# A change to a kernel

A Trainium2 kernel in raw Bass. Each change is traced through the code before it is run; then its result is given, and at the end why.

## The inputs

From the reference program:

~~~python
D_MODEL = 1024
BATCH = 1
SEQ = 512
DEPTH = 1
CHUNK = 128
RET_HEADS = 4
RET_DK = 128
RET_DV = 256
RET_QK_W = RET_HEADS * RET_DK
RET_V_W = RET_HEADS * RET_DV
SGU_GROUPS = 4
SGU_W = 1024
SGU_GW = SGU_W // SGU_GROUPS
D_FF = 2816
CONV_W = 3
ROPE_BASE = 10000.0
EPS = 1e-6
IN_SPLITS = (RET_QK_W, RET_QK_W, RET_V_W, RET_V_W, SGU_W, SGU_W, D_MODEL, D_MODEL)
IN_W = sum(IN_SPLITS)
HEAD_DIM = 64
A_HEADS = 8
A_KV_HEADS = 2
IDX_HEADS = 8
IDX_DIM = 64
TOPK_MAX = 256
B_HEADS = 8
B_KV_HEADS = 2
WINDOW = 128
Q_BLOCK = 128
D_FF_2 = 4 * D_MODEL
ROPE_THETA = 10000.0
RMS_EPS = 1e-6
LN_EPS = 1e-6
A_Q = A_HEADS * HEAD_DIM
A_KV = A_KV_HEADS * HEAD_DIM
IDX_Q = IDX_HEADS * IDX_DIM
B_Q = B_HEADS * HEAD_DIM
B_KV = B_KV_HEADS * HEAD_DIM
SPLIT_SIZES = (A_Q, A_KV, A_KV, IDX_Q, IDX_DIM, IDX_HEADS, B_Q, B_KV, B_KV, D_MODEL, D_MODEL)
D_IN = sum(SPLIT_SIZES)
_drawn_inputs = setup_inputs
def setup_inputs(seed=0):
    out = dict(first_inputs(seed))
    for name, value in second_inputs(seed + 1).items():
        if name != "x":
            out[name + "_2"] = value
    return out
def setup_inputs(seed=0):
    import zlib
    import numpy as np
    out = dict(_drawn_inputs(seed))
    spreads = {}
    factors = {'sgu_ln_b': 3.733,
     'b_spatial': 4.121,
     'conv_b': 3.042,
     'attn_norm_w_2': 8.0,
     'idx_k_norm_w_2': 8.0,
     'idx_k_norm_b_2': 8.0,
     'sinks_2': 41.012,
     'mlp_norm_w_2': 4.093,
     'final_norm_w_2': 8.05}
    for name, (base, spread) in spreads.items():
        noise = np.random.default_rng([zlib.crc32(name.encode()), seed]).standard_normal(out[name].shape)
        drawn = base * np.exp(spread * noise) if base else spread * noise
        out[name] = __import__('jax').numpy.asarray(drawn.astype(out[name].dtype))
    for name, factor in factors.items():
        out[name] = (out[name] * factor).astype(out[name].dtype)
    return out
~~~

## The kernel

This version passes the check below. Parts that the changes do not touch are left out, as marked.

~~~python
import concourse.bass as bass
from concourse import mybir
from contextlib import ExitStack
P = 128
D = 1024
S = 512
NT = S // P
KT = D // P
RET_H, RET_DK, RET_DV = 4, 128, 256
SGU_G = 4
FF = 2816
FB = FF // P
FF2 = 4096
HD = 64
HEADS, KV_HEADS = 8, 2
TOPK = min(256, S // 4)
EPS = 1e-6
# ... lines 18 to 33 left out
TILE = [0, 1, 2, 3, 3, 2, 1, 0]
# ... lines 35 to 43 left out
def attention_events():
    events = []
    for s in range(PAIRS + 7):
# ... lines 47 to 57 left out
        for n, at in enumerate(PARTS):
            if at == s:
                events.append(("part", n))
    return events
def has_ticket(kind, n):
    if kind == "part":
        return part_of(n)[2] == part_of(n)[3] - 1
    return kind != "values"
EVENTS = attention_events()
# ... lines 67 to 73 stand in the diff
           ("index1", 8), ("g_b_0", 1), ("index2", 8), ("g_b_1", 1), ("index3", 8), ("g_b_2", 1), ("b_T", 5),
           ("g_b_3", 5), ("a_q", 4), ("g_a", GA_IN), ("attention", len(TICKETED)), ("y_a", 8),
           ("out2", 8), ("h4", 8),
           ("up2_0", 16), ("down2_0", 8), ("up2_1", 16), ("down2_1", 8)]
UNITS = [("qkvg", 12), ("sv", 4), ("u", 4), ("a_ret", 4), ("y_ret", 4), ("a_sgu", 4), ("y_sgu", 4),
# ... lines 79 to 82 left out
    at, out = 0, {}
# ... lines 84 to 87 left out
T0, N_TICKETS = starts(TICKETS)
ROTATING, COLUMN_BANK, VALUES_BANK = 5, 5, 6
def banks():
    out, rotating = [], 0
    for t in range(N_TICKETS):
# ... lines 93 to 95 left out
        elif TICKETED[n][0] == "part":
            out.append(COLUMN_BANK)
        else:
            out.append(rotating % ROTATING)
            rotating += 1
    return out
# ... lines 102 to 108 stand in the diff
NEXT = {"out1": "up1", "down1": "kv_iq", "out2": "up2_0"}
def slot_tables():
    slot, free = {u: u % 2 for u in range(N_UNITS)}, {u: u for u in range(N_UNITS)}
    for phase, u in JOINT.items():
        slot[u], slot[u + 1] = (phase, 0), u % 2
        free[u], free[u + 1] = u - 1, u
        if phase in NEXT:
            slot[u + 2], slot[u + 3] = (u + 1) % 2, (phase, 1)
# ... lines 117 to 122 stand in the diff
    return T0["attention"] + TICKETED.index((kind, n))
def column_ticket(which, c):
    return event("part", next(n for n in range(len(PARTS)) if part_of(n)[:2] == (which, c) and has_ticket("part", n)))
B_KV = [T0["b_kv_0"], T0["b_kv_0"] + 1, T0["b_kv_1"], T0["b_kv_1"] + 1]
G_B = [T0["g_b_0"], T0["g_b_1"], T0["g_b_2"]] + [T0["g_b_3"] + n for n in range(5)]
G_A = [T0["g_a"] + c for c in range(GA_IN)] + [column_ticket(0, c) for c in range(GA_IN, KT)]
Y_B = [column_ticket(1, c) for c in range(KT)]
OTB_AT = 40
HI_AT = {1: U0["y_b"], GA_PARTS + 1: U0["y_b"] + 1, GA_PARTS + 9: U0["y_a"]}
def completion_order():
    order = list(range(N_TICKETS))
    for phase, h in (("out1", "h2"), ("down1", "h3"), ("out2", "h4")):
        o, h, k = T0[phase], T0[h], T0["kv_iq"]
        after = [o, o + 1, o + 2, o + 3, o + 4, h, h + 1, o + 5, o + 6, h + 2, h + 3, o + 7]
# ... lines 137 to 142 left out
class Count:
    def __init__(self, engine, sem):
        self.engine, self.sem, self.n = engine, sem, 0
    def up(self, instruction):
        instruction.then_inc(self.sem, 1)
        self.n += 1
    def wait(self):
        if self.n:
            self.engine.wait_ge(self.sem, self.n)
    def take(self, n=1):
        self.n += n
        self.engine.wait_ge(self.sem, self.n)
def two_blocks(nc: bass.Bass, a, out: bass.AP):
# ... lines 156 to 160 left out
    with ctx:
        BASE = (nc.sbuf_base + 31) // 32 * 32
        KB = 1024
        def at(name, shape, offset, dt=f32):
            return nc.alloc_sbuf_tensor_at(name, shape, dt, offset=int(BASE + offset))
        x = at("x", [P, NT, D], 0)
        hT_hi = at("hT_hi", [P, KT, S], 16 * KB, f32r)
        hT_lo = at("hT_lo", [P, KT, S], 32 * KB, f32r)
        h_added = at("h_added", [P, KT, S], 16 * KB)
        h_rows = at("h_rows", [P, KT, S], 32 * KB)
        raw = at("raw", [P, 2, UNIT], 48 * KB)
        w_hi = at("w_hi", [P, 2, UNIT], 64 * KB, f32r)
        w_lo = at("w_lo", [P, 2, UNIT], 80 * KB, f32r)
        gain = at("gain", [P, 2, D], 96 * KB)
        mask = at("mask", [P, NT, S], 96 * KB)
        small0 = 104 * KB
        ident = at("ident", [P, P], small0)
# ... lines 178 to 181 left out
        A = small0 + 3776 + 832
        eps = cells[:, 0:1]
        rms = cells[:, 160:168]
        rstd = cells[:, 168:176]
        sq = cells[:, 4:8]
# ... lines 187 to 196 left out
        silu_g = at("silu_g", [P, NT, D], A + 16 * KB)
        qk = at("qk", [P, 2, NT, S], A + 32 * KB)
# ... lines 199 to 203 left out
        decay = at("decay", [P, 3, STRIP], A + 80 * KB)
        o_stat = at("o_stat", [P, 88], A + int(92.5 * KB))
        sv_stat = at("sv_stat", [P, 72], A + 87 * KB)
        spatial_T = at("spatial_T", [P, SGU_G, P], A + int(90.5 * KB))
# ... lines 208 to 213 stand in the diff
        oT_hi = at("oT_hi", [P, KT, S], A, f32r)
        oT_lo = at("oT_lo", [P, KT, S], A + 16 * KB, f32r)
        yT_hi = at("yT_hi", [P, KT, S], A + 32 * KB, f32r)
# ... lines 217 to 265 left out
        out_rows = at("out_rows", [P, NT, D], A + 72 * KB)
# ... lines 267 to 274 left out
        ps = ctx.enter_context(nc.psum_tensor("ps", [P, 8, S], f32))
        def sem(name):
            return ctx.enter_context(nc.semaphore(name))
        x_loaded = [sem(f"x_loaded{t}") for t in range(NT)]
        tables_loaded = sem("tables_loaded")
        gains_loaded = sem("gains_loaded")
        raw_loaded = [sem(f"raw_loaded{s}") for s in range(2)]
# ... lines 282 to 288 stand in the diff
        dve_step = sem("dve_step")
        act_step = sem("act_step")
        eps_set = sem("eps_set")
# ... lines 292 to 298 left out
        ident_loaded = sem("ident_loaded")
# ... lines 300 to 305 left out
        qk_rotated = sem("qk_rotated")
# ... lines 307 to 333 left out
        out_made = sem("out_made")
        stored = sem("stored")
        def bank(t):
            return ps[:, BANK[t], :]
        def await_psum(engine, t, i=0):
            engine.wait_ge(psum_ready, i * 8 + (ORDER[t] + 1))
        def await_evacuated(engine, t, i=0):
            engine.wait_ge(evacuated[BANK[t]], i + (TURN[t] + 1))
        block = ctx.enter_context(nc.Block())
        @block.sync
        def _(sp):
            def load(u, src, k, i=0, per=0):
                if u >= 2 or per:
                    sp.wait_ge(unit_split, i * (2 * per) + 2 * (u - 1))
                if len(src.shape) == 4:
                    dst = raw[:, u % 2, :].rearrange("p (k h n) -> p k h n", k=k, h=2)
                    parts = [(dst[:, :, h, :], src[:, :, h, :]) for h in range(2)]
# ... lines 351 to 364 stand in the diff
                w = rows(name)
# ... lines 366 to 375 stand in the diff
                tables_loaded, 16)
            sp.dma_start(sink, a["sinks"][0, :].partition_broadcast(P)).then_inc(tables_loaded, 16)
            sp.dma_start(spatial[:, :, :], a["w_spatial"].rearrange("g p q -> p g q")).then_inc(tables_loaded, 16)
            sp.dma_start(conv_rows[:, 0:3, :], a["conv_w"].rearrange("t (j c) -> j t c", c=P)).then_inc(
                tables_loaded, 16)
            sp.dma_start(conv_rows[:, 3, :], a["conv_b"].rearrange("(j c) -> j c", c=P)).then_inc(tables_loaded, 16)
# ... lines 382 to 422 left out
            for phase, name in (("y_b", "w_branch_b"), ("y_a", "w_branch_a")):
                for j in range(2):
                    load(U0[phase] + j, rows(name)[:, :, j * 512:j * 512 + 512], 4)
            long("out2", "w_out2", 4)
            w_up2 = rows("w_up2")
            for half in range(2):
                with sp.Fori(0, 4) as i:
                    for j in range(2):
# ... lines 431 to 448 stand in the diff
                                            ALU.add).then_inc(unit_hi, 1)
# ... lines 450 to 459 stand in the diff
                if u % 2:
                    split(u)
                    u += 1
                with pool.Fori(0, (end - u) // 2) as i:
                    for s in range(2):
                        split(u + s, i)
                if (end - u) % 2:
# ... lines 467 to 473 stand in the diff
                split(u)
            split_all(U0["up1"] + 2, JOINT["down1"])
            for u in range(JOINT["down1"], U0["kv_iq"]):
                split(u)
# ... lines 478 to 491 left out
        def _(pe):
            h_in = Count(pe, h_made)
            def claim(t, i=0):
                if TURN[t]:
                    pe.wait_ge(evacuated[BANK[t]], i + TURN[t])
            def three(dst, a_hi, a_lo, b_hi, b_lo, start, stop):
                first = nc.tensor.matmul(dst, a_hi, b_hi, start=start, stop=False)
                nc.tensor.matmul(dst, a_hi, b_lo, start=False, stop=False)
                return first, nc.tensor.matmul(dst, a_lo, b_hi, start=False, stop=stop)
            def weights(u, k, n, i=0, per=0, wait=True):
                if wait:
                    pe.wait_ge(unit_split, i * (2 * per) + 2 * (u + 1))
                pair = slot_of(u + per)
                return [w[:, 0:k * n].rearrange("p (k n) -> p k n", k=k) for w in pair]
            def first_two_T(u, t, phase):
                for half in range(2):
                    for tt in (2 * half, 2 * half + 1):
                        await_h(phase, tt)
                    tok = slice(half * S // 2, (half + 1) * S // 2)
                    for c in range(4):
                        hi, lo = weights(u + c // 2, KT, 256, wait=half == 0 and c % 2 == 0)
# ... lines 513 to 516 left out
                        cc = slice(c % 2 * P, (c % 2 + 1) * P)
                        for kk in range(KT):
                            first, last = three(ps[:, BANK[t + c], tok], hi[:, kk, cc], lo[:, kk, cc],
                                                hT_hi[:, kk, tok], hT_lo[:, kk, tok], kk == 0, kk == KT - 1)
                            if half == 0 and c % 2 == 0 and kk == 0:
                                first.then_inc(unit_started, 1)
                        if half == 1:
                            last.then_inc(psum_ready, 1)
            def column(u, t, k, n, c, r_hi, r_lo, i=0, per=0, ready=None):
                hi, lo = weights(u, k, n, i, per, wait=c == 0)
                claim(t, i)
                for kk in range(k):
                    if ready:
                        ready(kk)
                    cc = slice(c * P, (c + 1) * P)
                    first, last = three(bank(t), hi[:, kk, cc], lo[:, kk, cc], r_hi[:, kk, :],
                                        r_lo[:, kk, :], kk == 0, kk == k - 1)
                    if c == 0 and kk == 0:
                        first.then_inc(unit_started, 1)
                last.then_inc(psum_ready, 1)
# ... lines 537 to 552 stand in the diff
                        claim(t + tt, i)
                    tok = slice(tt * P, (tt + 1) * P)
                    for kk in range(k):
                        first, last = three(ps[:, BANK[t + tt], 0:n], hT_hi[:, k0 + kk, tok],
                                            hT_lo[:, k0 + kk, tok], hi[:, kk, :], lo[:, kk, :],
                                            start and kk == 0, stop and kk == k - 1)
                        if tt == 0 and kk == 0:
                            first.then_inc(unit_started, 1)
                    if stop:
                        last.then_inc(psum_ready, 1)
            def unit_L(u, t, k0, l_hi, l_lo, start, stop, ready):
                hi, lo = weights(u, 2, D)
                for kk in range(2):
                    ready(k0 + kk)
                for tt in range(NT):
                    tok = slice(tt * P, (tt + 1) * P)
                    for half in range(2):
                        if start:
                            claim(t + 2 * tt + half)
                        for kk in range(2):
                            cc = slice(half * 512, half * 512 + 512)
                            first, last = three(bank(t + 2 * tt + half), l_hi[:, k0 + kk, tok],
                                                l_lo[:, k0 + kk, tok], hi[:, kk, cc], lo[:, kk, cc],
                                                start and kk == 0, stop and kk == 1)
                            if tt == 0 and half == 0 and kk == 0:
                                first.then_inc(unit_started, 1)
                        if stop:
                            last.then_inc(psum_ready, 1)
            def last_two_L(u, t, k0, l_hi, l_lo, ready, phase):
                both = [weights(u + j, 2, D, wait=j == 1) for j in range(2)]
                for kk in range(4):
                    ready(k0 + kk)
                for tt in range(NT):
                    tok = slice(tt * P, (tt + 1) * P)
                    for half in range(2):
                        cc = slice(half * 512, half * 512 + 512)
                        for kk in range(4):
                            hi, lo = both[kk // 2]
                            first, last = three(bank(t + 2 * tt + half), l_hi[:, k0 + kk, tok], l_lo[:, k0 + kk, tok],
                                                hi[:, kk % 2, cc], lo[:, kk % 2, cc], False, kk == 3)
                            if tt == 0 and half == 0 and kk % 2 == 0:
                                first.then_inc(unit_started, 1)
                        last.then_inc(psum_ready, 1)
# ... lines 596 to 605 left out
            def transposes(t, blocks, width=P):
                claim(t)
                for n, src in enumerate(blocks):
                    k = src.shape[0]
                    last = nc.tensor.transpose(ps[:, BANK[t], n * width:n * width + width], src, ident[0:k, 0:k])
                last.then_inc(psum_ready, 1)
            def h_transposes(phase, tt):
                h_in.take()
# ... lines 614 to 649 stand in the diff
            held = {}
            for kind, h in RETENTION:
                if kind == "scores":
                    for mb in range(NT):
                        claim(t)
                        nc.tensor.matmul(bank(t), kT[:, h, mb * P:(mb + 1) * P], qT[:, h, :],
# ... lines 656 to 658 left out
                else:
                    for mb in range(NT):
                        await_evacuated(pe, held[h, mb])
                    for pair in range(2):
                        claim(t)
                        for nn in range(2):
                            n0 = (2 * pair + nn) * P
                            for mb in range(NT):
                                last = nc.tensor.matmul(ps[:, BANK[t], nn * 256:nn * 256 + 256],
# ... lines 668 to 670 left out
                        last.then_inc(psum_ready, 1)
# ... lines 672 to 682 left out
            for c in range(KT):
                t = T0["mix"] + c
                claim(t)
                for n in range(NT):
                    last = nc.tensor.matmul(ps[:, BANK[t], n * P:(n + 1) * P], sv[:, n, c * P:(c + 1) * P],
                                            spatial_T[:, c // 2, :], start=True, stop=True)
                last.then_inc(psum_ready, 1)
            narrow("a_ret", hT_hi, hT_lo)
            for tt in range(NT):
                await_h("o_T", tt)
# ... lines 693 to 695 left out
            long("out1", 4, mT_hi, mT_lo, ready=lambda k: pe.wait_ge(lo_made, KT + k + 1), after="h2")
# ... lines 697 to 705 left out
            long("down1", FB // 2, f_hi, f_lo, ready=lambda k: pe.wait_ge(f_made, k + 1),
                 after="h3")
            def head_pairs(src, tt, t):
                transposes(t, [src[:, tt, r * P:(r + 1) * P] for r in range(4)])
            def await_tickets(base, n):
                for t in range(base, base + n):
                    await_evacuated(pe, t)
# ... lines 713 to 763 left out
            def column_part(n):
# ... lines 765 to 775 left out
                for kk in range(k * part // parts, k * (part + 1) // parts):
                    first, last = three(bank(t), hi[:, kk, col], lo[:, kk, col], r_hi[:, kk, :], r_lo[:, kk, :],
                                        kk == 0, kk == k - 1)
                    if cc == 0 and kk == 0:
                        first.then_inc(unit_started, 1)
                if part == parts - 1:
                    last.then_inc(psum_ready, 1)
# ... lines 783 to 787 left out
            for kind, s in EVENTS:
# ... lines 789 to 806 left out
                k0 = 0 if branch else max(tt - 1, 0)
                nk = tt + 1 - k0
                if kind == "logits":
                    t = event("logits", s)
                    q, k = (qT_a, kT_a) if branch else (qT_b, kT_b)
                    if branch and s == NT * HEADS:
                        for n in range(5):
                            await_evacuated(pe, event("a_T", n))
                    claim(t)
                    nc.tensor.matmul(ps[:, BANK[t], 0:nk * P], q[:, h % 4, tt * P:(tt + 1) * P],
                                     k[:, h // 4, k0 * P:(tt + 1) * P], start=True, stop=True).then_inc(psum_ready, 1)
# ... lines 818 to 820 left out
                else:
                    value = dsa_value if branch else swa_value
                    b = VALUES_BANK + turn % 2
                    if h == 0 and turn < 2:
                        await_evacuated(pe, max(t for t in range(T0["attention"]) if BANK[t] == b))
                    elif h == 0:
                        pe.wait_ge(o2_made, turn - 1)
                    await_evacuated(pe, event("probs_T", s))
                    for n in range(nk):
                        last = nc.tensor.matmul(ps[:, b, h * HD:(h + 1) * HD], probs_T[:, s % 2, n * P:(n + 1) * P],
                                                value(k0 + n, h // 4), start=n == 0, stop=n == nk - 1)
                    last.then_inc(values_made, 1)
            for turn in range(NT, 2 * NT):
                await_evacuated(pe, event("out_T", turn))
            for j in range(2):
                unit_T(U0["y_a"] + j, T0["y_a"] + 4 * j, 4, 512, oTa_hi, oTa_lo)
            long("out2", 4, m2_hi, m2_lo, ready=lambda k: pe.wait_ge(lo_made, 2 * KT + NT + k + 1), after="h4")
            for half in range(2):
                t, u = T0[f"up2_{half}"], U0[f"up2_{half}"]
                if half == 0:
                    first_two_T(u, t, "h4")
                for j in range(2 if half == 0 else 0, 8):
# ... lines 843 to 849 stand in the diff
            return FIRST_STEPS if kind == "none" else STEPS
        @block.scalar
        def _(act):
            step = Count(act, act_step)
            rms_out = Count(act, rms_made)
            x_added_in = Count(act, x_added)
            hi_out = Count(act, hi_made)
            hot_in = Count(act, hot)
            def evacuate(t, dst, func, src=None):
                await_psum(act, t)
# ... lines 860 to 866 stand in the diff
            def load_gain(n, src):
                act.dma_start(gain[:, n, :], src.partition_broadcast(P)).then_inc(gains_loaded, 16)
            def boundary(kind, tin, tout):
                step.up(nc.scalar.activation(sq[:, 1:2], eps, ACT.Sqrt))
                for which, tt in steps(kind):
                    tok = slice(tt * P, (tt + 1) * P)
                    rms_out.wait()
                    if which == "A" and kind == "norm":
                        b = BANK[tin + 2 * tt]
                        await_psum(act, tin + 2 * tt + 1)
                        step.up(nc.scalar.activation(h_added[:, :, tok],
                                                     ps[:, b:b + 2, :].rearrange("p b (k n) -> p (b k) n", k=4),
                                                     ACT.Square, accum_out=sq[:, 0:1]))
# ... lines 880 to 885 stand in the diff
                        elif kind == "plain":
                            for half in range(2):
                                await_evacuated(act, tin + 2 * tt + half)
                        else:
                            x_added_in.take()
                        squares = out_rows[:, tt, :] if tout is None else h_rows[:, :, tok]
                        row = x[:, tt, :] if tout is None else x[:, tt, :].rearrange("p (k n) -> p k n", k=KT)
                        step.up(nc.scalar.activation(squares, row, ACT.Square, accum_out=sq[:, 3:4]))
# ... lines 894 to 901 stand in the diff
                            await_psum(act, t)
# ... lines 903 to 908 stand in the diff
                     ps[:, BANK[T0["conv_cols"]], 0:8 * FB].rearrange("p (t j) -> p t j", t=4))
            evacuate(T0["spatial_T"], spatial_T[:, :, :], ACT.Copy,
                     bank(T0["spatial_T"]).rearrange("p (g q) -> p g q", g=SGU_G))
# ... lines 912 to 918 left out
            await_evacuated(act, T0["h1"] + 7)
            load_gain(0, a["sgu_ln_g"])
            load_gain(1, a["sgu_ln_b"])
# ... lines 922 to 935 stand in the diff
                    t += NT
                    continue
                if h + 2 < RET_H:
                    decay_exp(h + 2)
                for pair in range(2):
                    evacuate(t, o[:, 2 * pair:2 * pair + 2, h, :], ACT.Copy,
                             bank(t).rearrange("p (n e) -> p n e", n=2))
                    t += 1
            act.wait_ge(o_stats, NT * RET_H)
            nc.scalar.activation(o_stat[:, 60:76], o_stat[:, 13:45:2], ACT.Sqrt, bias=eps).then_inc(o_rms, 1)
# ... lines 946 to 948 left out
            await_evacuated(act, T0["ret"] + 19)
            act.dma_start(spatial_b[:, :, :].rearrange("p g q -> p (g q)"),
                          a["b_spatial"].rearrange("g q -> (g q)").partition_broadcast(P)).then_inc(
                              spatial_b_loaded, 16)
            act.wait_ge(sv_stats, NT)
            nc.scalar.activation(sv_stat[:, 64:68], sv_stat[:, 49:57:2], ACT.Sqrt, bias=eps).then_inc(sv_rms, 1)
# ... lines 955 to 981 left out
            await_evacuated(act, T0["h2"] + 7)
            load_gain(0, a["g_post_ffn"])
            load_gain(1, a["attn_norm"])
            def up_unit(j, i=0):
# ... lines 986 to 988 left out
                for c in range(2):
                    await_psum(act, t + c, i)
                    col = i * 4 + (j + c * FB)
                    nc.scalar.activation(taps[:, j % 2, c, :], bank(t + c), ACT.Identity,
                                         bias=conv[:, 3, bass.ds(col, 1)],
                                         scale=conv[:, 1, bass.ds(col, 1)]).then_inc(centre, 1)
                if j or not isinstance(i, int):
                    give_hi(U0["up1"] + j + 2, i, 4)
                await_evacuated(act, t, i)
# ... lines 998 to 1087 left out
            for kind, s in EVENTS:
                if kind == "logits":
# ... lines 1090 to 1094 left out
                    nc.scalar.activation(probs[:, s % 4, 0:nk * P], probs[:, s % 4, 0:nk * P], ACT.Exp,
                                         bias=nm[:, turn % 2, h:h + 1], scale=-1.0,
                                         accum_out=rs[:, turn % 2, h:h + 1]).then_inc(probs_made, 1)
# ... lines 1098 to 1111 left out
                elif kind == "out_T":
                    t = event("out_T", s)
                    view = bank(t).rearrange("p (k n) -> p k n", k=4)
                    tok = slice(TILE[s] * P, (TILE[s] + 1) * P)
# ... lines 1116 to 1126 left out
                elif kind == "part":
                    which, c, part, parts = part_of(s)
# ... lines 1129 to 1134 left out
            await_evacuated(act, event("logits", PAIRS - 1))
# ... lines 1136 to 1149 left out
            for half in range(2):
                for i in range(2):
                    for j in range(8):
                        t = T0[f"up2_{half}"] + j
                        await_evacuated(act, t, i)
                        nc.scalar.activation(f2_t[:, j % 4, :], f2_t[:, j % 4, :], ACT.Square).then_inc(squared, 1)
                        act.wait_ge(squared, i * 8 + (16 * half + j + 1))
                        nc.scalar.activation(f2_hi[:, bass.ds(i * 8 + j, 1), :], f2_t[:, j % 4:j % 4 + 1, :],
                                             ACT.Copy).then_inc(f2_hi_made, 1)
                        u = U0[f"up2_{half}"] + 4 * i + j // 2 + 2
                        if j % 2 and u != U0["up2_0"] + 2:
                            give_hi(u)
                after = U0["up2_1"] if half == 0 else N_UNITS
# ... lines 1163 to 1168 stand in the diff
            rms_in = Count(dve, rms_made)
            h_out = Count(dve, h_made)
            hi_in = Count(dve, hi_made)
            hot_out = Count(dve, hot)
            lo_out = Count(dve, lo_made)
            V = nc.vector
            def boundary(kind, tin, tout, post, pre):
                for which, tt in steps(kind):
                    c = 2 * tt + (which == "B")
                    tok = slice(tt * P, (tt + 1) * P)
                    if which == "A" and kind == "norm":
# ... lines 1180 to 1182 left out
                        for half in range(2):
                            t = tin + 2 * tt + half
                            V.scalar_tensor_tensor(h_added[:, 4 * half:4 * half + 4, tok],
# ... lines 1186 to 1188 left out
                                                   ALU.mult, ALU.mult).then_inc(evacuated[BANK[t]], 1)
                        for half in range(2):
                            await_evacuated(dve, tin + 2 * tt + half)
                        row = x[:, tt, :].rearrange("p (k n) -> p k n", k=KT)
                        V.tensor_tensor(row, row, h_added[:, :, tok], ALU.add).then_inc(x_added, 1)
                    elif which == "A" and kind == "plain":
                        for half in range(2):
                            t = tin + 2 * tt + half
# ... lines 1197 to 1202 stand in the diff
                            dve.wait_ge(x_loaded[tt], 16)
                        elif kind == "plain":
                            for half in range(2):
                                await_evacuated(dve, tin + 2 * tt + half)
                        step.up(V.reciprocal(rstd[:, c:c + 1], rms[:, c:c + 1]))
                        step.wait()
                        if tout is None:
                            V.scalar_tensor_tensor(out_rows[:, tt, :], x[:, tt, :], rstd[:, c:c + 1], gain[:, pre, :],
# ... lines 1211 to 1222 stand in the diff
                            dst = (slice(None), slice(4 * half, 4 * half + 4), slice(tt * P, (tt + 1) * P))
                            hi_in.take()
                            V.tensor_tensor(hT_lo[dst], bank(t).rearrange("p (k n) -> p k n", k=4),
                                            hT_hi[dst].bitcast(f32), ALU.subtract).then_inc(evacuated[BANK[t]], 1)
            def low(u, n=UNIT):
                hi, lo = slot_of(u)
                dve.wait_ge(hi_given, hi_count(u))
# ... lines 1230 to 1237 stand in the diff
            step.up(V.tensor_scalar(nsink, sink, -1.0, None, ALU.mult))
            step.wait()
            V.tensor_tensor(gm[1], gm[0], lg, ALU.min).then_inc(gamma_arg, 1)
            dve.wait_ge(gamma_exp, 1)
            step.up(V.tensor_scalar(gm[3], gm[2], 2.0, None, ALU.add))
# ... lines 1243 to 1263 left out
            def rope(src, dst, heads, half, table, tt, tmp, tile_of, count):
# ... lines 1265 to 1273 left out
                last = V.tensor_tensor(tb, t4[:, :, ::-1, :], s, ALU.mult)
                if tile_of is None:
                    step.up(last)
                else:
                    last.then_inc(evacuated[BANK[tile_of]], 1)
                    await_evacuated(dve, tile_of)
# ... lines 1280 to 1286 left out
            def decay_args(h):
# ... lines 1288 to 1292 left out
                V.tensor_tensor(decay[:, h % 2, :], decay[:, h % 2, :], decay[:, 2, :], ALU.add).then_inc(decay_arg, 1)
# ... lines 1294 to 1654 left out
~~~

## The check

Each version is built for the chip and then run in the instruction-level simulator with its race detector on. The run must end, and the outputs must be finite and agree with the reference within bounds. A version can fail by a data race, a semaphore race, a deadlock, NaN or inf, wrong values, a read of memory that it has not written, or a refusal by the build. The simulator fills memory that was never written with NaN and refuses most reads of bytes that still belong to an earlier tile.

## Change 1, to the kernel above

~~~diff
--- before.py
+++ after.py
@@ -67,7 +67,7 @@
 TICKETED = [e for e in EVENTS if has_ticket(*e)]
 RETENTION = [("scores", 0), ("scores", 1), ("values", 0), ("scores", 2), ("values", 1),
              ("scores", 3), ("values", 2), ("values", 3)]
-TICKETS = [("h1", 8), ("conv_cols", 1), ("spatial_T", 1), ("qkvg", 24), ("qk_T", 8), ("ret", 24), ("sv", 8),
+TICKETS = [("h1", 8), ("conv_cols", 1), ("spatial_T", 1), ("qkvg", 20), ("qk_T", 8), ("g_end", 4), ("ret", 24), ("sv", 8),
            ("u", 8), ("o_T", 8), ("mix", 8), ("a_ret", 8), ("y_ret", 8), ("a_sgu", 8), ("y_sgu", 8),
            ("out1", 8), ("h2", 8), ("up1", 2 * FB), ("down1", 8), ("h3", 8),
            ("kv_iq", 4), ("iq_ik", 4), ("b_q", 4), ("b_kv_0", 2), ("i_T", 5), ("b_kv_1", 2),
@@ -102,7 +102,6 @@
 BANK = banks()
 TURN = [BANK[:t].count(BANK[t]) for t in range(N_TICKETS)]
 U0, N_UNITS = starts(UNITS)
-WARM = 12
 UNIT = 2048
 GIVEN = [0, *range(U0["out1"], N_UNITS)]
 JOINT = {phase: U0[phase] + n - 2 for phase, n in (("out1", 4), ("down1", FB // 2), ("out2", 4), ("down2_1", 8))}
@@ -117,6 +116,8 @@
             free[u + 2], free[u + 3], free[u + 4] = u + 1, u + 1, u + 3
     return slot, free
 SLOT, FREE = slot_tables()
+def raw_count(u):
+    return 32 * (u // 2 + u % 2)
 def hi_count(u):
     return sum((v in GIVEN) == (u in GIVEN) for v in range(u + 1))
 def event(kind, n):
@@ -208,6 +209,7 @@
         spatial = at("spatial", [P, SGU_G, P], A)
         conv_rows = at("conv_rows", [2 * FB, 4, P], A + 2 * KB)
         sv = at("sv", [P, NT, D], A + 48 * KB)
+        idle = at("idle", [P, P + S], A + 48 * KB, f32r)
         uT = at("uT", [P, KT, S], A + 64 * KB)
         spatial_b = at("spatial_b", [P, SGU_G, P], A + 80 * KB)
         mix_t = at("mix_t", [P, 2, S], A + 82 * KB)
@@ -282,7 +284,13 @@
         unit_hi = sem("unit_hi")
         hi_given = sem("hi_given")
         unit_split = sem("unit_split")
-        first_low = sem("first_low")
+        first_loaded = [sem(f"first_loaded{h}") for h in range(2)]
+        first_hi = sem("first_hi")
+        idle_set = sem("idle_set")
+        ones_set = sem("ones_set")
+        gain_made = sem("gain_made")
+        tail_squares = sem("tail_squares")
+        tail_bias = sem("tail_bias")
         unit_started = sem("unit_started")
         psum_ready = sem("psum_ready")
         evacuated = [sem(f"evacuated{b}") for b in range(8)]
@@ -351,14 +359,12 @@
                 else:
                     dst = raw[:, u % 2, 0:k * src.shape[2]].rearrange("p (k n) -> p k n", k=k)
                     parts = [(dst[:, h:h + k // 2, :], src[:, h:h + k // 2, :]) for h in (0, k // 2)]
-                for part, of in parts:
-                    sp.dma_start(part, of).then_inc(raw_loaded[u % 2], 16)
+                for h, (part, of) in enumerate(parts):
+                    sp.dma_start(part, of).then_inc(raw_loaded[u % 2] if u else first_loaded[h], 16)
             def load_x(t):
                 sp.dma_start(x[:, t, :], a["x"][0, t * P:(t + 1) * P, :]).then_inc(x_loaded[t], 16)
             load_x(0)
-            sp.dma_start(gain[:, 0, :], a["g_pre_mix"].partition_broadcast(P)).then_inc(gains_loaded, 16)
             load_x(1)
-            sp.dma_start(ident[:, :], a["ident"]).then_inc(ident_loaded, 16)
             def rows(name):
                 return a[name].rearrange("(k p) n -> p k n", p=P)
             def wide(name, c, n=512):
@@ -366,10 +372,11 @@
                 return [w[:, h * 4:h * 4 + 4, c:c + n] for h in range(2)]
             w1 = rows("w_in")
             u = U0["qkvg"]
-            for h, src in enumerate(wide("w_in", 0)):
-                load(u + h, src, 4)
-                for t in ((2,), (3,))[h]:
-                    load_x(t)
+            first, second = wide("w_in", 0)
+            load(u, first, 4)
+            load_x(2)
+            load_x(3)
+            load(u + 1, second, 4)
             for src, dst in ((a["rope1"], rope1), (a["distance"], distance), (a["rope2"], rope2), (a["band"], band)):
                 sp.dma_start(dst[:], src).then_inc(tables_loaded, 16)
             sp.dma_start(lg, a["ret_decay_logit"].rearrange("a h -> (a h)").partition_broadcast(P)).then_inc(
@@ -431,18 +438,20 @@
                         load(U0[f"up2_{half}"] + j,
                              w_up2[:, :, bass.ds(i * 512 + (half * 2048 + j * 256), 256)], KT, i, 2)
                 long(f"down2_{half}", "w_down2", 8, 16 * half)
-            for t in range(NT):
+            for t in range(NT - 1):
                 sp.wait_ge(out_made, t + 1)
                 sp.dma_start(out[0, t * P:(t + 1) * P, :], out_rows[:, t, :]).then_inc(stored, 16)
-            sp.wait_ge(stored, 16 * NT)
+            sp.wait_ge(out_made, NT)
+            sp.dma_start(out[0, S - P:S, 0:D // 2], out_rows[:, NT - 1, 0:D // 2]).then_inc(stored, 16)
+            sp.wait_ge(stored, 16 * (NT + 1))
         @block.gpsimd
         def _(pool):
-            def split(u, i=0, first=False, n=UNIT):
+            def split(u, i=0, n=UNIT):
                 s = u % 2
                 hi, lo = slot_of(u)
                 given = u in GIVEN
                 if not given:
-                    pool.wait_ge(raw_loaded[s], i * 32 + 32 * (u // 2 + 1))
+                    pool.wait_ge(raw_loaded[s], i * 32 + raw_count(u))
                     if u >= 2:
                         pool.wait_ge(unit_started, i * 2 + FREE[u])
                     nc.gpsimd.tensor_tensor(hi[:, 0:n], raw[:, s, 0:n], zero.broadcast_to([P, n]),
@@ -450,10 +459,6 @@
                 pool.wait_ge(hi_given if given else unit_hi, i * 2 + hi_count(u))
                 for half in range(2):
                     c = slice(half * n // 2, (half + 1) * n // 2)
-                    if first:
-                        c = slice((2 + half) * n // 4, (3 + half) * n // 4)
-                    if first and half == 1:
-                        pool.wait_ge(first_low, 1)
                     nc.gpsimd.tensor_tensor(lo[:, c], raw[:, s, c], hi[:, c].bitcast(f32),
                                             ALU.subtract).then_inc(unit_split, 1)
             def split_all(u, end):
@@ -467,7 +472,6 @@
                     split(end - 1)
             nc.gpsimd.memset(zero, 0.0).then_inc(zero_set, 1)
             pool.wait_ge(zero_set, 1)
-            split(0, first=True)
             split(1)
             split_all(2, U0["out1"])
             for u in range(U0["out1"], U0["up1"]):
@@ -537,16 +541,27 @@
             def unit_T(u, t, k, n, r_hi, r_lo, i=0, per=0, ready=None):
                 for c in range(n // P):
                     column(u, t + c, k, n, c, r_hi, r_lo, i, per, None if c else ready)
-            def unit_N(u, t, k, n, k0, start, stop, i=0, per=0, after=None, tiles=range(NT)):
+            def first_unit(t):
+                h_transposes("h1", 0)
+                h_transposes("h1", 1)
+                warm(T0["h1"] + 4, 6)
+                hi, lo = weights(0, 4, 512, wait=False)
+                for tt in range(NT):
+                    await_h("h1", tt)
+                    claim(t + tt)
+                    tok = slice(tt * P, (tt + 1) * P)
+                    for kk in range(4):
+                        if tt == 0 and kk % 2 == 0:
+                            pe.wait_ge(unit_split, 1 + kk // 2)
+                        first, last = three(bank(t + tt), hT_hi[:, kk, tok], hT_lo[:, kk, tok], hi[:, kk, :],
+                                            lo[:, kk, :], kk == 0, False)
+                        if tt == 0 and kk == 0:
+                            first.then_inc(unit_started, 1)
+                        if tt == 1 and kk % 2:
+                            h_transposes("h1", 2 + kk // 2)
+                table_transposes()
+            def unit_N(u, t, k, n, k0, start, stop, i=0, per=0, tiles=range(NT)):
                 for tt in tiles:
-                    if after:
-                        for next_ in ((0, 1), (2,), (3,), ())[tt]:
-                            h_transposes(after, next_)
-                            if after == "h1" and next_ == NT - 1:
-                                table_transposes()
-                            if next_ == (1 if after == "h1" else 0):
-                                keep_warm(T0[after] + 2 * next_ + 2, WARM)
-                        await_h(after, tt)
                     if tt == tiles[0]:
                         hi, lo = weights(u, k, n, i, per, wait=tt == 0)
                     if start:
@@ -614,36 +629,42 @@
                 for half in range(2):
                     transposes(T0[phase] + 2 * tt + half,
                                [h_rows[:, 4 * half + n, tt * P:(tt + 1) * P] for n in range(4)])
-            def keep_warm(t, n):
-                claim(t)
+            def warm(t, n):
                 for _ in range(n):
-                    nc.tensor.transpose(bank(t)[:, 0:P], ident[:, :], ident[:, :])
+                    nc.tensor.matmul(bank(t), idle[:, 0:P], idle[:, P:P + S], start=True, stop=True)
             def await_h(phase, tt):
                 for half in range(2):
                     await_evacuated(pe, T0[phase] + 2 * tt + half)
             def narrow(phase, r_hi, r_lo, ready=None):
                 for j in range(4):
                     unit_T(U0[phase] + j, T0[phase] + 2 * j, KT, 256, r_hi, r_lo, ready=ready if j == 0 else None)
-            def wide(phase, n=512, after=None):
+            def wide(phase, n=512):
                 for h in range(2):
-                    unit_N(U0[phase] + h, T0[phase], 4, n, 4 * h, h == 0, h == 1, after=None if h else after)
+                    unit_N(U0[phase] + h, T0[phase], 4, n, 4 * h, h == 0, h == 1)
             def table_transposes():
                 pe.wait_ge(tables_loaded, 16 * 9)
                 transposes(T0["conv_cols"], [conv_rows[:, n, :] for n in range(4)], 2 * FB)
                 transposes(T0["spatial_T"], [spatial[:, g, :] for g in range(SGU_G)])
+            pe.wait_ge(idle_set, 1)
+            warm(T0["h1"] + 5, 10)
+            pe.wait_ge(gains_loaded, 16)
+            pe.wait_ge(ones_set, 1)
+            for half in range(2):
+                nc.tensor.matmul(ps[:, 6 + half, :], gain[0:1, 1, 0:P], gain[0:1, 0, half * S:half * S + S],
+                                 start=True, stop=True).then_inc(gain_made, 1)
+            warm(T0["h1"] + 5, 6)
             pe.wait_ge(ident_loaded, 16)
-            for b in range(2):
+            first_unit(T0["qkvg"])
+            unit_N(U0["qkvg"] + 1, T0["qkvg"], 4, 512, 4, False, True)
+            for n in range(1, 6):
+                if n == 5:
+                    for tt in range(NT):
+                        for w in range(2):
+                            pe.wait_ge(qk_rotated, 4 * w + tt + 1)
+                            transposes(T0["qk_T"] + 2 * tt + w, [qk[:, w, tt, h * P:(h + 1) * P] for h in range(RET_H)])
                 for h in range(2):
-                    unit_N(U0["qkvg"] + 2 * b + h, T0["qkvg"] + 4 * b, 4, 512, 4 * h, h == 0, h == 1,
-                           after=None if b or h else "h1")
-            with pe.Fori(1, 3) as i:
-                for b in range(2):
-                    for h in range(2):
-                        unit_N(U0["qkvg"] + 2 * b + h, T0["qkvg"] + 4 * b, 4, 512, 4 * h, h == 0, h == 1, i, 4)
-            for tt in range(NT):
-                for w in range(2):
-                    pe.wait_ge(qk_rotated, 4 * w + tt + 1)
-                    transposes(T0["qk_T"] + 2 * tt + w, [qk[:, w, tt, h * P:(h + 1) * P] for h in range(RET_H)])
+                    unit_N(U0["qkvg"] + 2 * n + h, T0["qkvg"] + 4 * n if n < 5 else T0["g_end"], 4, 512, 4 * h,
+                           h == 0, h == 1)
             for t in range(T0["qk_T"], T0["qk_T"] + 8):
                 await_evacuated(pe, t)
             t = T0["ret"]
@@ -843,7 +864,8 @@
                     unit_T(u + j, t + 2 * j, KT, 256, hT_hi, hT_lo)
                 long(f"down2_{half}", 8, f2_hi, f2_lo,
                      ready=lambda k, half=half: pe.wait_ge(f2_made, 16 * half + k + 1))
-        FIRST_STEPS = [("B", 0), ("B", 1), ("C", 0), ("C", 1), ("B", 2), ("B", 3), ("C", 2), ("C", 3)]
+        FIRST_STEPS = [("B", 0), ("B", 1), ("W", 0), ("C", 0), ("W", 1), ("C", 1), ("B", 2), ("B", 3), ("C", 2),
+                       ("C", 3)]
         STEPS = [("A", 0), ("B", 0), ("A", 1), ("C", 0), ("B", 1), ("A", 2), ("C", 1), ("B", 2),
                  ("A", 3), ("C", 2), ("B", 3), ("C", 3)]
         def steps(kind):
@@ -860,7 +882,7 @@
                 nc.scalar.activation(dst, bank(t) if src is None else src, func).then_inc(evacuated[BANK[t]], 1)
             def give_hi(u, i=0, per=0, started=False, n=UNIT):
                 s = u % 2
-                act.wait_ge(raw_loaded[s], i * (16 * per) + 32 * (u // 2 + 1))
+                act.wait_ge(raw_loaded[s], i * (16 * per) + raw_count(u))
                 if started:
                     act.wait_ge(unit_started, FREE[u])
                 nc.scalar.activation(slot_of(u)[0][:, 0:n], raw[:, s, 0:n], ACT.Copy).then_inc(hi_given, 1)
@@ -880,6 +902,22 @@
                         step.wait()
                         rms_out.up(nc.scalar.activation(rms[:, 2 * tt:2 * tt + 1], sq[:, 0:1], ACT.Sqrt,
                                                         bias=eps, scale=1.0 / D))
+                    elif which == "W":
+                        half = slice(tt * UNIT // 2, (tt + 1) * UNIT // 2)
+                        act.wait_ge(first_loaded[tt], 16)
+                        nc.scalar.activation(w_hi[:, 0, half], raw[:, 0, half], ACT.Copy).then_inc(
+                            hi_given if tt else first_hi, 1)
+                    elif which == "B" and tout is None and tt == NT - 1:
+                        for half in range(2):
+                            cc = slice(half * D // 2, (half + 1) * D // 2)
+                            await_evacuated(act, tin + 2 * tt + half)
+                            nc.scalar.activation(h_rows[:, 4 * half:4 * half + 4, tok],
+                                                 x[:, tt, cc].rearrange("p (k n) -> p k n", k=4), ACT.Square,
+                                                 accum_out=sq[:, 3 * half:3 * half + 1]).then_inc(tail_squares, 1)
+                        act.wait_ge(tail_squares, 2)
+                        act.wait_ge(tail_bias, 1)
+                        rms_out.up(nc.scalar.activation(rms[:, 2 * tt + 1:2 * tt + 2], sq[:, 3:4], ACT.Sqrt,
+                                                        bias=sq[:, 2:3], scale=1.0 / D))
                     elif which == "B":
                         if kind == "none":
                             act.wait_ge(x_loaded[tt], 16)
@@ -894,8 +932,6 @@
                         step.wait()
                         rms_out.up(nc.scalar.activation(rms[:, 2 * tt + 1:2 * tt + 2], sq[:, 3:4], ACT.Sqrt,
                                                         bias=eps, scale=1.0 / D))
-                        if kind == "none" and tt == 1:
-                            give_hi(0)
                     elif which == "C" and tout is not None:
                         for half in range(2):
                             t = tout + 2 * tt + half
@@ -903,6 +939,8 @@
                             hi_out.up(nc.scalar.activation(
                                 hT_hi[:, 4 * half:4 * half + 4, tt * P:(tt + 1) * P],
                                 bank(t).rearrange("p (k n) -> p k n", k=4), ACT.Copy))
+            act.dma_start(gain[0:1, 0, :], a["g_pre_mix"][None, :]).then_inc(gains_loaded, 16)
+            act.dma_start(ident[:, :], a["ident"]).then_inc(ident_loaded, 16)
             act.wait_ge(eps_set, 1)
             boundary("none", None, T0["h1"])
             evacuate(T0["conv_cols"], conv[:, :, :], ACT.Copy,
@@ -922,14 +960,15 @@
             for b in range(2):
                 for tt in range(NT):
                     evacuate(T0["qkvg"] + 8 + 4 * b + tt, v[:, tt, b * 512:b * 512 + 512], ACT.Copy)
-            for b in range(2):
-                for tt in range(NT):
-                    evacuate(T0["qkvg"] + 16 + 4 * b + tt, silu_g[:, tt, b * 512:b * 512 + 512], ACT.Silu)
+            for tt in range(NT):
+                evacuate(T0["qkvg"] + 16 + tt, silu_g[:, tt, 0:512], ACT.Silu)
             for tt in range(NT):
                 for w, dst in ((0, qT), (1, kT)):
                     t = T0["qk_T"] + 2 * tt + w
                     evacuate(t, dst[:, :, tt * P:(tt + 1) * P], ACT.Copy,
                              bank(t).rearrange("p (h n) -> p h n", h=RET_H))
+            for tt in range(NT):
+                evacuate(T0["g_end"] + tt, silu_g[:, tt, 512:1024], ACT.Silu)
             t = T0["ret"]
             for kind, h in RETENTION:
                 if kind == "scores":
@@ -1163,6 +1202,8 @@
                 for u in range(U0[f"down2_{half}"] + 2, min(after + 2, N_UNITS)):
                     give_hi(u, started=True)
             boundary("plain", T0["down2_1"], None)
+            act.wait_ge(out_made, NT + 1)
+            act.dma_start(out[0, S - P:S, D // 2:D], out_rows[:, NT - 1, D // 2:D]).then_inc(stored, 16)
         @block.vector
         def _(dve):
             step = Count(dve, dve_step)
@@ -1197,6 +1238,24 @@
                             cc = slice(half * 512, half * 512 + 512)
                             await_psum(dve, t)
                             V.tensor_tensor(x[:, tt, cc], bank(t), x[:, tt, cc], ALU.add).then_inc(evacuated[BANK[t]], 1)
+                            if tout is None and tt == NT - 1:
+                                await_evacuated(dve, t)
+                                step.up(V.tensor_tensor(out_rows[:, tt, cc], x[:, tt, cc], gain[:, pre, cc], ALU.mult))
+                    elif which == "W":
+                        dve.wait_ge(hi_given if tt else first_hi, 1)
+                        half = slice(tt * UNIT // 2, (tt + 1) * UNIT // 2)
+                        V.tensor_tensor(w_lo[:, 0, half], raw[:, 0, half], w_hi[:, 0, half].bitcast(f32),
+                                        ALU.subtract).then_inc(unit_split, 1)
+                    elif which == "B" and tout is None and tt == NT - 1:
+                        dve.wait_ge(tail_squares, 1)
+                        V.tensor_scalar(sq[:, 2:3], sq[:, 0:1], 1.0 / D, EPS, ALU.mult, ALU.add).then_inc(tail_bias, 1)
+                        rms_in.take()
+                        step.up(V.reciprocal(rstd[:, c:c + 1], rms[:, c:c + 1]))
+                        step.wait()
+                        for half in range(2):
+                            cc = slice(half * 512, half * 512 + 512)
+                            V.tensor_scalar(out_rows[:, tt, cc], out_rows[:, tt, cc], rstd[:, c:c + 1], None,
+                                            ALU.mult).then_inc(out_made, 1)
                     elif which == "B":
                         rms_in.take()
                         if kind == "none":
@@ -1211,12 +1270,10 @@
                                                    ALU.mult, ALU.mult).then_inc(out_made, 1)
                         else:
                             row, g = [r.rearrange("p (k n) -> p k n", k=KT) for r in (x[:, tt, :], gain[:, pre, :])]
+                            if kind == "none":
+                                g = ps[:, 6:8, :].rearrange("p b (k n) -> p (b k) n", k=4)
                             h_out.up(V.scalar_tensor_tensor(h_rows[:, :, tok], row, rstd[:, c:c + 1], g,
                                                             ALU.mult, ALU.mult))
-                        if kind == "none" and tt == 1:
-                            dve.wait_ge(hi_given, 1)
-                            V.tensor_tensor(w_lo[:, 0, 0:UNIT // 2], raw[:, 0, 0:UNIT // 2],
-                                            w_hi[:, 0, 0:UNIT // 2].bitcast(f32), ALU.subtract).then_inc(first_low, 1)
                     elif which == "C" and tout is not None:
                         for half in range(2):
                             t = tout + 2 * tt + half
@@ -1230,8 +1287,10 @@
                 for c in (slice(0, n // 2), slice(n // 2, n)):
                     V.tensor_tensor(lo[:, c], raw[:, u % 2, c], hi[:, c].bitcast(f32),
                                     ALU.subtract).then_inc(unit_split, 1)
+            V.memset(idle[:, :].bitcast(f32), 0.0).then_inc(idle_set, 1)
             V.memset(eps, EPS).then_inc(eps_set, 1)
-            dve.wait_ge(gains_loaded, 16)
+            V.memset(gain[0:1, 1, 0:P], 1.0).then_inc(ones_set, 1)
+            dve.wait_ge(gain_made, 2)
             boundary("none", None, T0["h1"], None, 0)
             dve.wait_ge(tables_loaded, 16 * 9)
             step.up(V.tensor_scalar(gm[0], lg, -1.0, None, ALU.mult))
~~~

### Trace

1. The diff hunk by hunk.
 - TICKETS: `qkvg` 24→20, new `g_end` 4 after `qk_T`. Total unchanged.
 - `WARM` removed; `raw_count(u)` added.
 - `idle` [P, 640] f32r at A+48 KB, over `sv`.
 - Semaphores: `first_low` removed; `first_loaded`, `first_hi`, `idle_set`, `ones_set`, `gain_made`, `tail_squares`, `tail_bias` added.
 - SP: unit 0 loads count on `first_loaded`; the gain and `ident` loads move to ACT; x tiles 2 and 3 go between units 0 and 1; the last output tile is stored in two halves.
 - Pool: `split(0, first=True)` removed; it begins with `split(1)`.
 - PE: `first_unit`, `warm`, a gain broadcast into banks 6 and 7, qkvg unrolled, qk transposes before group 5.
 - ACT: first DMAs, "W" steps, tail "B" step, `g_end` evacuations, half of the last store.
 - DVE: memsets, gain read from PSUM, "W" steps making `w_lo` and raising `unit_split`, tail normalisation.

2. Tickets and banks. T0: h1 0–7, conv_cols 8, spatial_T 9, qkvg 10–29, qk_T 30–37, g_end 38–41, ret 42. The first lines of `banks()` are left out. `ps[:, b:b + 2, :]` in "A" and eight open tickets in `out1` need eight banks outside attention, so t mod 8 is taken. Does `claim` in `first_unit` wait for a transpose issued later? Tickets 10–13 sit on banks 2–5 with TURN 1, and wait on h1 tickets 2–5. Tickets 2 and 3 are tile 1, already transposed; 4 and 5 are tile 2, issued at `tt == 1` with kk = 1, before tt = 2. Tile 3 (tickets 6, 7) is issued at kk = 3. No cycle under that mapping.

3. Gain broadcast in banks 6 and 7. Tile 3's transposes write those banks. Can they overwrite the gain while DVE still reads it? `h_transposes` begins with `h_in.take()`, the fourth `h_made`, which is raised by the `scalar_tensor_tensor` of B 3 itself, the last reader of `ps[:, 6:8, :]`. DVE first waits `gain_made` 2, and PE waits `gains_loaded` 16 and `ones_set` 1. The Trainium skill's PSUM page allows VectorE one PSUM tensor input; here `row` is SBUF, so the operand is legal. Shapes are [P, 8, 128] on all sides. Closed by `h_in.take()`.

4. Warm matmuls. `idle` is set by DVE's memset, `idle_set` 1 is awaited. Banks are 5 and then 4, each claimed by nobody yet; tickets 5 and 4 come later on the same PE queue, with start set. Later writers over A+48 KB are partly in left-out lines; those printed lie behind psum_ready of later matmuls. The memset goes through a bitcast to f32; no printed line refuses it.

5. Raw counts. Unit 0 no longer raises `raw_loaded[0]`. Unit 2: raw_count = 32·(1+0) = 32, its own two DMAs. Unit 1: 32·(0+1) = 32. Unit 3: 64. Unit 4: 64. These agree with the loads, since slot 0 lost exactly 32.

6. `hi_given` and `unit_hi`. W 0 raises `first_hi`, W 1 raises `hi_given`: one increment for unit 0, which matches `hi_count(0)` = 1. Unit 1 is not in GIVEN, so `hi_count(1)` = 1 on `unit_hi`. Counts are right.

7. `unit_split` at the start. Unit 0's two increments now come from DVE:
`V.tensor_tensor(w_lo[:, 0, half], raw[:, 0, half], ...).then_inc(unit_split, 1)`.
Before, both came from Pool's `split(0, first=True)`, ahead of `split(1)` on the same queue. Unit 1's two increments come from Pool in `split(1)`. Question: is anything ordering Pool's increments after DVE's? Pool's waits for u = 1 are `zero_set` 1, `raw_loaded[1]` ≥ 32, and `unit_hi` ≥ 1, the last one raised by Pool itself. The `if u >= 2` wait on `unit_started` does not apply. So Pool depends only on the DMAs of unit 1.
   SP issues those freely: `load(u + 1, second, 4)` has u = 1 < 2, so no `unit_split` wait holds it, and x tiles 2 and 3 in front are plain issues. DVE's W 0, by contrast, stands behind B 0, B 1, `gain_made` and ACT's `first_hi`. Nothing orders the two engines.

8. Who waits on low values? PE in `first_unit`: `pe.wait_ge(unit_split, 1 + kk // 2)`, that is ≥ 1 before kk = 0 and ≥ 2 before kk = 2, meant as W 0 and W 1. A schedule in which Pool's first half of unit 1 comes first meets ≥ 1, and PE reads `w_lo[:, 0, ...]` while DVE has not written it.
   A second waiter: SP's load of unit 2 has `sp.wait_ge(unit_split, 2 * (u - 1))` = 2, guarding `raw[:, 0, :]`. Pool's two increments for unit 1 can meet it while ACT and DVE still read unit 0 from raw slot 0. The Trainium skill's architecture page says engines run in parallel and synchronise only through semaphores, so the usual timing gives no order. The wait for unit 1, ≥ 4, is sound, since all four must have arrived.

9. Could another chain close this? ACT's and DVE's W steps do not wait on Pool, Pool does not wait on `first_hi`, `hi_given` or `first_loaded`, and the `first_low` wait that tied Pool to DVE has been removed. No chain closes for SP's wait ≥ 2; it can be met by different increments.

10. `g_end` order. PE: groups 0–4 (tickets 10–29), transposes 30–37, then 38–41; ACT evacuates 16–19 of qkvg, then qk_T, then g_end. Same order, no cycle. Units for n = 5 are U0+10 and U0+11, the last two of twelve.

11. Tail. DVE's adds for tile 3 are awaited before the gain multiply; ACT squares each half into `sq[:, 0:1]` and `sq[:, 3:4]`; the bias is sq0/D + EPS, and Sqrt(sq3/D + bias) is the full root. `out_made` reaches 3 + 2 = 5; SP waits 4, ACT waits 5, all from DVE. `stored` is 3 + 1 + 1 = 5 DMAs, 80 = 16·(NT + 1). ACT's squares of half 0 land in `h_rows` while PE may still run half 1 of the last tile; whether `slot_of` puts the joint weights there is left out, so nothing is claimed.

12. Forecast. The counts, banks and tail close on printed lines. What remains is `unit_split` shared by DVE for unit 0 and Pool for unit 1 with no order, with PE waiting for 1 and 2 and SP for 2. The early refill of `raw` depends on timing, but the ambiguous wait is present in every schedule, so the race detector should report a semaphore race first; a data race on `raw` is the same fault's second face.

Verdict before the run: it fails with a semaphore race (chance of passing: 14 in 100).

### Result

The version failed with a semaphore race.

~~~text
SemaphoreRace: Pool (I-684) increments semaphore 110:unit_split from 2 to 3 and is not ordered after SP (I-168)'s wait for it >= 2, which can be met by DVE (I-10009) (incremented it to 1), DVE (I-10015) (incremented it to 2) and also by DVE (I-10009) (incremented it to 1) and this update: on hardware the wait may pass after either.
~~~

## Trying a fix

Steps 7 to 9 found this fault. Pool (I-684) raises `unit_split` from 2 to 3 in `split(1)`, and SP's wait >= 2 can count it with DVE's first increment instead of DVE's second. Pool needs both DVE increments first; waiting after the `hi` write keeps that write early.

~~~diff
--- before.py
+++ after.py
@@ -458,4 +458,6 @@
                                             ALU.add).then_inc(unit_hi, 1)
                 pool.wait_ge(hi_given if given else unit_hi, i * 2 + hi_count(u))
+                if u == 1:
+                    pool.wait_ge(unit_split, 2)
                 for half in range(2):
                     c = slice(half * n // 2, (half + 1) * n // 2)
~~~

Until Pool passes its new wait, only DVE's W 0 and W 1 can raise `unit_split`. Pool's increments therefore follow the two that PE and SP count, so the waits for 1 and 2 have one meaning. DVE reaches W 1 without Pool: tile 0's transposes precede PE's wait on the split, so no cycle forms. The counts stay the same. The remaining risk is a hidden fault in the tail, where the squares land in `h_rows` and part of `slot_of` is left out. Chance of passing: 80 in 100.

The patched version deadlocked.

~~~text
DeadlockException: Deadlock detected!
simulate(): machine quiescent with 21 timeline(s) still parked — deadlock:
  core 0 I-10142: parked on SemWait { wait: SyncWait { sync_type: semaphore, id: 120, ant_name: Some("psum_ready"), wait_mode: sem_ge_imm, wait_value: Some(43), wait_reg: None }, receive_overhead_ns: 7 }
  core 0 I-10144: parked on DeviceAcquire { device: Engine { engine: DVE, component: WAIT_STAGE }, role: OTHER, parts: DeviceParts { mask: 65535, mode: 0 } }
  core 0 I-10146: parked on DeviceAcquire { device: Engine { engine: DVE, component: WAIT_STAGE }, role: OTHER, parts: DeviceParts { mask: 65535, mode: 0 } }
  core 0 I-10148: parked on DeviceAcquire { device: Engine { engine: DVE, component: WAIT_STAGE }, role: OTHER, parts: DeviceParts { mask: 65535, mode: 0 } }
[cut]
~~~

### A second try, on top of the first

The first patch removed the race; a hidden deadlock now shows. The printed part of the message, cut after four timelines, has DVE's I-10142 waiting for `psum_ready` 43. That is ticket 42, the first of `ret`; DVE's `qkvg` tickets would end at 17. The guard `if u >= 2 or per:` serves loop loads whose base unit is 0 or 1, so left-out SP lines likely load `qkvg` with per 4. Such a load for unit 4 has u = 0, and the change's `if u else first_loaded[h]` sends its 32 to `first_loaded`. `raw_loaded[0]` stays at 32 while Pool waits for 64, and PE stalls at unit 4. Step 5 missed this. Only the call for true unit 0 has u = 0 and per = 0, so the choice must test both, at the one line that makes it.

~~~diff
--- before.py
+++ after.py
@@ -361,5 +361,5 @@
                     parts = [(dst[:, h:h + k // 2, :], src[:, h:h + k // 2, :]) for h in (0, k // 2)]
                 for h, (part, of) in enumerate(parts):
-                    sp.dma_start(part, of).then_inc(raw_loaded[u % 2] if u else first_loaded[h], 16)
+                    sp.dma_start(part, of).then_inc(raw_loaded[u % 2] if u or per else first_loaded[h], 16)
             def load_x(t):
                 sp.dma_start(x[:, t, :], a["x"][0, t * P:(t + 1) * P, :]).then_inc(x_loaded[t], 16)
~~~

Units 4 and 8 then raise `raw_loaded[0]`, which reaches 64 for unit 4, 96 for unit 6 and so on, as `raw_count` and the loop term ask. Each `first_loaded` semaphore gets 16 once. Pool and PE can pass unit 4. The loop itself rests on left-out lines, though the guard points to it. Everything after unit 4 is untested in this version, so a fault at `g_end` or in the tail may still show. Chance of passing: 80 in 100.

The patched version passed the check.

The run confirms that both patched lines together pass; the second line was not tested without the first, and the patched version was not run on a chip. Together they cure both faults. Sending looped loads to `first_loaded` was a guess at left-out SP lines, which the pass supports. Given up is the overlap of Pool's low halves of unit 1 with DVE's "W" steps. A separate semaphore for unit 0, awaited by PE and SP, would keep it, if every later count of `unit_split` is lowered by 2 (not run).

## Why change 1 failed

The deciding rule is the settled one for counted waits: an increment that a wait did not count, but that could meet it instead of one that it counted, is safe only if it is ordered after the wait, or after the increments that the wait counted. Pool's increments for unit 1 had neither order. In the passing kernel both increments for unit 0 came from Pool, ahead of unit 1 on one queue, with `first_low` tying in DVE's part.

The deadlock has its own rule: a counter must receive every increment that its waits count. Before the change every load raised `raw_loaded[u % 2]`. `raw_count` takes only unit 0's 32 out of slot 0, but the test `if u` also sends a looped load whose base unit is 0 to `first_loaded`. That such loads exist rests on left-out lines; the pass supports it.

A run on the chip of a version with only the race could give wrong values: SP could refill `raw[:, 0, :]` while the second half is still being read (not run).

The trace in hindsight. Steps 7 and 8 decided the race: Pool unordered against DVE, and SP's wait for 2. The first result settles the SP wait; PE's wait for 2 is not named there.

Step 8 is false where it lets PE pass its wait for 1 and read `w_lo[:, 0, ...]` before DVE has written it. PE first passes `await_h("h1", 0)`, whose `evacuated` increments come from DVE's C 0, and DVE runs W 0 before C 0. The first half of `w_lo` is therefore written by then. W 1 comes after C 0, so that wait does not protect the second half; `claim` for ticket 10 does, since it waits for ticket 2 on bank 2, which DVE's C 1 evacuates after W 1.

Step 9 is false in "Pool does not wait on `first_hi`, `hi_given`": `split` does wait on `hi_given` for units in `GIVEN` from `U0["out1"]` on. Before unit 1 it does not, so the conclusion stands for SP's wait for 2.

Step 5's "These agree with the loads, since slot 0 lost exactly 32" rested on left-out load calls, and the runs speak against it. The removed PE loop calls `unit_N(U0["qkvg"] + 2 * b + h, ..., i, 4)`, which points to SP loads of the same form, with u = 0 and a nonzero `per`. With only the race mended the version deadlocked, and with `u or per` added the patched version passed.

Step 12's "The counts, banks and tail close on printed lines" and "What remains is `unit_split`" are therefore false as well: the load counts did not close, and a second fault remained. Step 2's mod 8 banks also rested on left-out lines.

To carry over. When part of a counted semaphore's increments moves to another engine, check for each wait value whether increments of the other engine can reach it first, and what orders the two. When some increments move to another semaphore, check that the test which picks them matches no other call, looped calls with the same base index included.
